# A change to a kernel

A Trainium2 kernel in raw Bass. Each change is traced through the code before it is run; then its result is given, and at the end why.

## The inputs

From the reference program:

~~~python
D_MODEL = 1024
BATCH = 1
SEQ = 1024
DEPTH = 1
SSM_WIDTH = D_MODEL // 2
SSM_GROUP = 16
SSM_GROUPS = SSM_WIDTH // SSM_GROUP
SSM_STATE = 64
SSM_CHUNK_MAX = 512
DT_MIN = 1e-3
DT_MAX = 1e-1
ATTN_HEADS = 8
HEAD_DIM = 64
ATTN_WIDTH = ATTN_HEADS * HEAD_DIM
IDX_HEADS = 8
IDX_DIM = 64
IDX_SCALE = (IDX_HEADS * IDX_DIM) ** -0.5
TOPK_MAX = 256
Q_BLOCK = 128
RMS_EPS = 1e-6
IN_WIDTHS = (
    SSM_WIDTH,
    SSM_WIDTH,
    ATTN_WIDTH,
    HEAD_DIM,
    HEAD_DIM,
    ATTN_WIDTH,
    IDX_HEADS * IDX_DIM,
    IDX_DIM,
    IDX_HEADS,
    D_MODEL,
    D_MODEL,
)
IN_COLS = sum(IN_WIDTHS)
IN_SPLITS = tuple(int(s) for s in np.cumsum(IN_WIDTHS)[:-1])
D_MIX = 2 * D_MODEL
D_ATT = D_MIX // 2
ATT_HEAD_DIM = 64
ATT_HEADS = D_ATT // ATT_HEAD_DIM
ATT_STEPS = 128
DILATIONS = (1, 4, 16)
D_SSM = D_MIX - D_ATT
SSM_HEAD_DIM = 64
SSM_HEADS = D_SSM // SSM_HEAD_DIM
SSM_GROUPS_2 = 2
SSM_STATE_2 = 128
CONV_WIDTH = 4
CHUNK = 128
NORM_EPS = 1e-5
def setup_inputs(seed=0):
    out = dict(first_inputs(seed))
    for name, value in second_inputs(seed + 1).items():
        if name != "x":
            out[name + "_2"] = value
    return out
def setup_inputs(seed=0):
    import zlib
    import numpy as np
    out = dict(_drawn_inputs(seed))
    spreads = {}
    factors = {'norm_g': 8.0,
     'b_mod': 8.0,
     'a_re': 64.0,
     'a_im': 64.0,
     'b_re': 64.0,
     'b_im': 64.0,
     'c_re': 64.0,
     'c_im': 64.0,
     'log_dt': 64.0,
     'b_glu': 50.274,
     'conv_b_2': 3.46,
     'ln_b_2': 2.676}
    for name, (base, spread) in spreads.items():
        noise = np.random.default_rng([zlib.crc32(name.encode()), seed]).standard_normal(out[name].shape)
        drawn = base * np.exp(spread * noise) if base else spread * noise
        out[name] = __import__('jax').numpy.asarray(drawn.astype(out[name].dtype))
    for name, factor in factors.items():
        out[name] = (out[name] * factor).astype(out[name].dtype)
    return out
~~~

## The kernel

This version passes the check below. Parts that the changes do not touch are left out, as marked.

~~~python
from contextlib import ExitStack
import numpy as np
import concourse.bass as bass
from concourse import mybir
F32 = mybir.dt.float32
BF16 = mybir.dt.bfloat16
ALU = mybir.AluOpType
ACT = mybir.ActivationFunctionType
AX_X = mybir.AxisListType.X
P = 128
SEQ = 1024
D = 1024
KD = D // P
NT = SEQ // P
# ... lines 15 to 24 left out
TOPK = 256
IDX_SCALE = 512.0 ** -0.5
# ... lines 27 to 34 left out
BIG = 1.0e30
# ... lines 36 to 41 left out
PI2_B = float(np.float32(0.0019350051879882812))
PI2_C = TWO_PI - PI2_A - PI2_B
SIN_SCALE = 6.2831845
HALF_PI = float(np.float32(np.pi / 2))
# ... lines 46 to 55 left out
CONSTS, NCONST = prefix([
    ("ident", 128), ("tri", 128), ("ones", 128), ("step", 256), ("ahead_fill", 128), ("ahead_big", 128)])
# ... lines 58 to 72 left out
    units[a:a + 16] = [(f"zs{m % 2}", m // 2) for m in range(16)]
    first["zs1"] = a + 1
    return units, first
UNITS, FIRST = unit_plan()
WHOLE = {"small", "qi", "q", "gate0", "gate1"}
SPLIT_LOADS = [n for n in LOADS if n not in WHOLE]
LOW, HIGH = 0, 1
PRODUCTS = ((LOW, HIGH), (HIGH, LOW), (HIGH, HIGH))
WIDE_BANKS = 4
PAIR0 = FIRST["pair0"]
# ... lines 83 to 89 stand in the diff
    return range(start, end)
def unit_bank(u):
    if UNITS[u][0] in ("gb1", "gate0"):
        return 0
    return u % 2 if FIRST["zs0"] <= u < PAIR_END else u % WIDE_BANKS
def bank_before(u):
    for v in range(u - 1, -1, -1):
        if unit_bank(v) == unit_bank(u):
            return v
    return None
def layer_kernel(nc, x, mods, loads, params, consts, rows, alibi, out, x2_dram, gates_dram, q_dram):
    ctx = ExitStack()
    with ctx:
        def sb(name, shape):
            return ctx.enter_context(nc.sbuf_tensor(name, shape, F32))
        def sem(name):
            return ctx.enter_context(nc.semaphore(name))
        W = sb("W", [P, 2, LOADW])
        hT = sb("hT", [P, KD, SEQ])
        arena = sb("arena", [P, 31744])
# ... lines 110 to 112 left out
        ps = ctx.enter_context(nc.psum_tensor("ps", [P, 8, BANK], F32))
        def area(a, n, pattern=None, **k):
            v = arena[:, a:a + n]
            return v.rearrange(pattern, **k) if pattern else v
# ... lines 117 to 121 left out
        def parts(v):
            b = v.bitcast(BF16)
            names = "abc"[:len(v.shape) - 2]
            lead = " ".join(names)
            return b.rearrange(f"p {lead} (n two) -> p {lead} n two", two=2)
        def low(v):
            b = parts(v)
            return b[:, :, LOW] if len(v.shape) == 2 else b[:, :, :, LOW]
        def high(v):
            b = parts(v)
            return b[:, :, HIGH] if len(v.shape) == 2 else b[:, :, :, HIGH]
        def little(n, pattern=None, **k):
            v = small[:, cursor[0]:cursor[0] + n]
# ... lines 135 to 143 stand in the diff
        qT1 = qiT
        gbT = area(0, 8192, "p (f t) -> p f t", f=KD)
        kiT = area(8704, 1024)
        ytile = area(8704, 1024)
        kiT_odd = area(26112, 1024)
        kT1 = area(9728, 1024)
        vw = area(10752, 1024, "p (t c) -> p t c", t=NT)
        U = area(11776, 4096, "p (g c) -> p g c", g=PAIRS)
# ... lines 152 to 157 stand in the diff
        relu_sl = [area(24064 + 1024 * s, 1024) for s in range(2)]
        tmp = [area(28160 + 512 * s, 512) for s in range(4)]
        XR = area(0, 8192, "p (t d) -> p t d", t=NT)
        gate = area(8704, 1024)
        frow = area(9728, 1024)
        bgate = area(24064, 1024)
        BH = area(15872, 1024, "p (r g s q) -> p r g s q", r=2, g=BATCH_PAIRS, s=SUB)
        CE = area(16896, 2048, "p (r g s q) -> p r g s q", r=2, g=BATCH_PAIRS, s=8)
        BT = area(18944, 1024, "p (r g m) -> p r g m", r=2, g=BATCH_PAIRS)
# ... lines 167 to 172 left out
        Z = area(0, 8192, "p (t d) -> p t d", t=NT)
        xs = area(8192, 8192, "p (t d) -> p t d", t=NT)
        mixS = area(8192, 8192, "p (f t) -> p f t", f=KD)
        BTf = area(16384, 2048, "p (g t) -> p g t", g=2)
        CTf = area(18432, 2048, "p (g t) -> p g t", g=2)
        Btok = area(20480, 2048, "p (t g n) -> p t g n", t=NT, g=2)
# ... lines 179 to 188 left out
        YA = area(0, 8192, "p (t d) -> p t d", t=NT)
        pq, pk_high, pk_low = ([area(at_ + 4096 * s, 1024).bitcast(BF16).rearrange("p (h t) -> p h t", h=2)
                                for s in range(2)] for at_ in (16384, 17408, 19456))
        pv_ = [area(18432 + 4096 * s, 1024, "p (t c) -> p t c", t=NT) for s in range(2)]
        mixA = area(16384, 8192, "p (f t) -> p f t", f=KD)
# ... lines 194 to 197 left out
        res = area(0, 8192, "p (t d) -> p t d", t=NT)
# ... lines 199 to 204 left out
        zt = little(1024)
        kT1_odd = zt
        ss = little(8)
        ss2 = little(8)
        ssp = little(64)
        rs = little(8)
        csil = little(8)
        sc1 = little(8)
        shf = little(8)
        gam = little(8)
        half_pi = little(1)
        dts, ard, aid, kk, th, r1, r2 = (little(16) for _ in range(7))
        pw = little(160, "p (r k g) -> p r k g", r=2, k=5)
        coef = little(32, "p (r g) -> p r g", r=2)
        frac = little(16)
        rho = little(16)
        mx = little(8)
        mneg4 = little(4)
        den = little(128)
        rden = little(16)
# ... lines 225 to 230 stand in the diff
        s_con = sem("constants_loaded")
        s_x = [sem(f"x_loaded{h}") for h in range(2)]
        s_modw = [sem(f"modulation_loaded{m}") for m in range(4)]
        s_macc = sem("modulation_summed")
        s_mcol = sem("modulation_turned")
        s_unit = sem("unit_multiplied")
        s_free = sem("unit_evacuated")
        s_v = sem("vector_step")
        s_a = sem("scalar_step")
# ... lines 240 to 246 stand in the diff
        s_high = sem("pair_high_parts")
        s_zero = sem("key_halves_zeroed")
        s_h2 = sem("second_hT_high")
        s_mixh = {n: sem(f"{n}_mix_high") for n in ("ssm", "att")}
        s_csil = sem("silu_c_ready")
        s_ssq = sem("squares_summed")
        s_mean = sem("mean_square_ready")
        s_root = sem("root_ready")
        s_xn = sem("tile_normalised")
        s_xt = sem("tile_transposed")
        s_mod = sem("scale_shift_ready")
        s_htv = sem("hT_written_by_vector")
        s_hta = sem("hT_written_by_scalar")
# ... lines 260 to 262 left out
        s_mask = sem("masks_ready")
# ... lines 264 to 283 left out
        s_spill = [sem(f"gate_stored{i}") for i in range(3)]
# ... lines 285 to 305 left out
        s_nrm = {n: [sem(f"{n}_{w}") for w in ("squares", "mean", "root", "scaled", "transposed", "placed")]
# ... lines 307 to 311 left out
        s_att = [{w: sem(f"att{b}_{w}") for w in ("scores", "biased", "exp", "transposed", "copied", "weighted",
                                                  "read", "yT", "yT_used")} for b in (1, 2)]
        block = ctx.enter_context(nc.Block())
        def unit_end(name):
            return max(u for u, (load, _) in enumerate(UNITS) if load == name) + 1
# ... lines 317 to 321 left out
        def sc_at(i):
            return SC[:, 64 * i * (i + 1):64 * i * (i + 1) + P * (i + 1)]
        def turned(n):
            return n % KD, n // KD
        def mod_weights(m):
            return W[:, m, :] if m < 2 else hT[:, 4 * m - 8:4 * m - 4, :].rearrange("p k t -> p (k t)")
        items1 = [(i, h, i, h) for i in range(NT) for h in range(HEADS1)]
        items2 = [(h, i, i, h) for h in range(HEADS2) for i in range(NT)]
# ... lines 330 to 340 left out
        def _(sp):
            def load(n):
                if n >= 2:
                    sp.wait_ge(s_unit, unit_end(LOADS[n - 2]))
# ... lines 345 to 348 left out
            nc.sync.dma_start(XR0[:, 0:4, :], x[0:512].rearrange("(t p) d -> p t d", p=P)).then_inc(s_x[0], 16)
            nc.sync.dma_start(ck[:], consts).then_inc(s_con, 16)
            nc.sync.dma_start(mod_weights(0), mods[0]).then_inc(s_modw[0], 16)
            nc.sync.dma_start(XR0[:, 4:8, :], x[512:1024].rearrange("(t p) d -> p t d", p=P)).then_inc(s_x[1], 16)
# ... lines 353 to 356 left out
            for n in range(1, len(LOADS)):
# ... lines 358 to 364 left out
                if name == "zb":
                    for slot in range(2):
                        sp.wait_ge(s_qst[slot], 16 * 4)
                    nc.sync.dma_start(qT1.rearrange("p f t -> p (f t)"), q_dram).then_inc(s_qback, 16)
                if name in SPILLED:
                    for u in range(FIRST[name], unit_end(name)):
                        slot, _ = spill_slot(u)
                        at_ = (4 * int(name[2]) + UNITS[u][1] // 2) * SEQ + (UNITS[u][1] % 2) * 512
                        sp.wait_ge(s_free, u + 1)
                        nc.sync.dma_start(gates_dram[int(name[1] == "b"), :, at_:at_ + 512], stage[slot])\
                            .then_inc(s_spill[slot], 16)
        @block.gpsimd
        def _(pool):
            chain = [0]
            def link(ins):
                chain[0] += 1
                ins.then_inc(s_g, 1)
                pool.wait_ge(s_g, chain[0])
            def mult(o, a, b):
                return nc.gpsimd.tensor_tensor(o, a, b, ALU.mult)
            def split(name):
                n = LOADS.index(name)
                pool.wait_ge(s_w[n % 2], 16 * (n // 2 + 1))
                w = W[:, n % 2, :]
                for a in range(0, LOADW, 512):
                    v = w[:, a:a + 512]
                    last = nc.gpsimd.tensor_tensor(low(v), v, high(v), ALU.subtract)
                last.then_inc(s_pack, 1)
                pool.wait_ge(s_pack, SPLIT_LOADS.index(name) + 1)
            nc.gpsimd.memset(kT1[64:128, :], 0.0).then_inc(s_zero, 1)
            nc.gpsimd.memset(kiT[64:128, :], 0.0).then_inc(s_zero, 1)
# ... lines 396 to 403 stand in the diff
                t1, t2 = (area(31368 + 64 * n, 64, "p (g q) -> p g q", g=BATCH_PAIRS) for n in range(2))
                cr = par("cr").rearrange("p (g q) -> p g q", g=PAIRS)[:, gs, :]
                ci = par("ci").rearrange("p (g q) -> p g q", g=PAIRS)[:, gs, :]
                if b:
                    pool.wait_ge(s_yps, b)
                for k in range(5):
                    er = pw[:, 0, k, gs].unsqueeze(2).to_broadcast([P, BATCH_PAIRS, PG])
                    ei = pw[:, 1, k, gs].unsqueeze(2).to_broadcast([P, BATCH_PAIRS, PG])
                    mult(t1, cr, er)
                    link(mult(t2, ci, ei))
                    for half in range(2):
                        rows_, cols = slice(64 * half, 64 * half + 64), slice(PG * half, PG * half + PG)
                        last = nc.gpsimd.tensor_tensor(CE[rows_, 0, :, 3 + k, cols], t1[rows_], t2[rows_], ALU.subtract)
# ... lines 417 to 420 left out
                    for half in range(2):
                        rows_, cols = slice(64 * half, 64 * half + 64), slice(PG * half, PG * half + PG)
                        last = nc.gpsimd.tensor_tensor(CE[rows_, 1, :, 3 + k, cols], t1[rows_], t2[rows_], ALU.subtract)
# ... lines 424 to 428 left out
            def turns(b):
# ... lines 430 to 432 left out
                link(mult(turn, con("step").unsqueeze(1).to_broadcast([P, BATCH_PAIRS, NCH]),
                          frac[:, gs].unsqueeze(2).to_broadcast([P, BATCH_PAIRS, NCH])))
                link(nc.gpsimd.tensor_scalar(sinT, cosT, ROUND, None, ALU.add))
                link(nc.gpsimd.tensor_scalar(sinT, sinT, ROUND, None, ALU.subtract))
                nc.gpsimd.tensor_tensor(sinT, cosT, sinT, ALU.subtract).then_inc(s_turn, 1)
                pool.wait_ge(s_turn, b + 1)
            def gelu_low(b):
                pool.wait_ge(s_ya, b + 1)
                v = yaT[:, b, :]
                nc.gpsimd.tensor_tensor(low(v), v, high(v), ALU.subtract).then_inc(s_yalow, 1)
# ... lines 443 to 454 stand in the diff
            for b, name in ((1, "ga1"), (2, "gb0"), (3, "glu")):
                turns(b)
                output_blocks(b)
                split(name)
                gelu_low(b - 1)
            gelu_low(3)
            split("zb")
            for slot in range(2):
                pool.wait_ge(s_spill[slot], 16 * 8)
            nc.gpsimd.dma_start(mT.rearrange("p f t -> p (f t)"), gates_dram[0]).then_inc(s_back[0], 16)
            for c in range(8):
# ... lines 466 to 471 left out
                nc.gpsimd.tensor_tensor(low(za), za, high(za), ALU.subtract).then_inc(s_comb, 1)
# ... lines 473 to 485 left out
            for slot, times in enumerate((12, 12, 8)):
                pool.wait_ge(s_spill[slot], 16 * times)
            nc.gpsimd.dma_start(gbT.rearrange("p f t -> p (f t)"), gates_dram[1]).then_inc(s_back[1], 16)
            pool.wait_ge(s_att[0]["yT_used"], NT)
# ... lines 490 to 513 left out
            for t in range(NT):
# ... lines 515 to 518 left out
            for m in range(16):
# ... lines 520 to 522 left out
                mult(d, d, cbm[m % 2].unsqueeze(1).to_broadcast([P, 8, CHUNK])).then_inc(s_mt, 1)
# ... lines 524 to 527 left out
            for j in range(8):
                pool.wait_ge(s_free, FIRST[f"pair{j}"] + 8)
                z_ = YA[:, :, j * P:(j + 1) * P]
                t_ = zt.rearrange("p (t c) -> p t c", t=NT)
# ... lines 532 to 536 left out
            pool.wait_ge(s_x2st, 16 * NT)
# ... lines 538 to 542 left out
            for t in range(NT):
                pool.wait_ge(s_ln[5], t + 1)
                nc.gpsimd.dma_start(out[t * P:(t + 1) * P, :], res[:, t, :]).then_inc(s_out, 16)
            pool.wait_ge(s_out, 16 * NT)
        @block.tensor
        def _(pe):
            mm = nc.tensor.matmul
            def operands(name, i):
                whole = name in WHOLE
                w = W[:, LOADS.index(name) % 2, :]
                def weights(steps, k, c0, n):
# ... lines 554 to 561 stand in the diff
                    return KD, [(full, lambda k: csil[:, k:k + 1].to_broadcast([P, P]),
                                 lambda k: weights(KD, k, 0, 512))]
                if name == "small" and i >= 4:
                    return KD, [(slice(j * P, j * P + 72), lambda k, t=4 * (i - 4) + j: acts(hT, k, t * P, P),
                                 lambda k: weights(KD, k, 256, 72)) for j in range(4)]
                if name == "glu":
                    c0 = (i % 2) * 512 + (i // 4) * P
                    h0 = ((i // 2) % 2) * 512
                    return 4, [(full, lambda k: weights(4, k, c0, P), lambda k: acts(yaT, k, h0, 512))]
                if name in ("ao", "bo"):
                    src = zaT if name == "ao" else ybT
                    return 4, [(full, lambda k: weights(4, k, (i // 2) * P, P), lambda k: acts(src, k, half, 512))]
                if name in ("out0", "out1", "zs0", "zs1"):
                    src = mT if name[0] == "o" else hT
                    return KD, [(full, lambda k: acts(src, k, i * P, P), lambda k: weights(KD, k, 0, 512))]
                if name == "dt":
                    return KD, [(slice(t * 16, t * 16 + 16), lambda k, t=t: acts(hT, k, t * P, P),
                                 lambda k: weights(KD, k, 0, 16)) for t in range(NT)]
                if name[:4] == "pair" and i >= 4:
                    return KD, [(slice(j * 256, j * 256 + 256), lambda k, t=2 * (i - 4) + j: acts(hT, k, t * P, P),
                                 lambda k: weights(KD, k, 256, 256)) for j in range(2)]
# ... lines 583 to 586 left out
                return KD, [(full, lambda k: weights(KD, k, (i // 2) * P, P), lambda k: acts(hT, k, half, 512))]
            def unit(u, share=None):
                name, i = UNITS[u]
                n = LOADS.index(name)
                whole = name in WHOLE
                if i == 0 and share != 1:
                    if whole:
# ... lines 594 to 609 left out
                for (cols, lhs, rhs), span in spans:
# ... lines 611 to 613 left out
                    for k in span:
                        left, right = lhs(k), rhs(k)
                        o = ps[:, unit_bank(u), cols]
                        if whole:
# ... lines 618 to 622 left out
                if share != 0:
                    last.then_inc(s_unit, 1)
            def units(name):
                for u in range(FIRST[name], unit_end(name)):
# ... lines 627 to 640 left out
            def attention(sems, items, groups, q_of, k_of, v_of, tiles, filler=None, extra=None):
                pending = []
                def weigh(pend):
                    n, g, b0, nb = pend
                    outer, inner, i, _ = items[n]
# ... lines 646 to 653 left out
                for n in range(len(items) + 1):
                    if n < len(items):
# ... lines 656 to 660 left out
                        for a in range(0, keys, BANK):
                            e = min(a + BANK, keys)
                            for m, k in enumerate(keys_of_part):
# ... lines 664 to 685 left out
            def turn_input(n):
# ... lines 687 to 689 left out
                if n >= 6:
                    pe.wait_ge(s_hta if n % 2 else s_htv, (n - 6) // 2 + 1)
                for j in range(4):
                    last = nc.tensor.transpose(ps[:, 2 + n % 6, j * P:(j + 1) * P],
                                               XR0[:, 4 * half + j, k * P:(k + 1) * P], ident)
# ... lines 695 to 698 left out
            for m in range(4):
                pe.wait_ge(s_macc, m + 1)
                for ct in range(4):
                    last = mm(ps[:, 0, 4 * m + ct:4 * m + ct + 1], mod_sum[m][:, ct * P:(ct + 1) * P], ones[:, 0:1],
# ... lines 703 to 706 left out
            pe.wait_ge(s_htv, 8)
            pe.wait_ge(s_hta, 8)
# ... lines 709 to 711 left out
            pe.wait_ge(s_free, unit_end("qi"))
            n = 0
            for i in range(2, NT):
                for h in range(HEADS1):
                    if n >= 2:
                        pe.wait_ge(s_ixr, n - 1)
                    keys = P * (i + 1)
                    for a in range(0, keys, BANK):
                        e = min(a + BANK, keys)
                        last = mm(ps[:, 4 + 2 * (n % 2) + a // BANK, 0:e - a], qiT[:, h // 2, i * P:(i + 1) * P],
                                  (kiT_odd if h % 2 else kiT)[:, a:e], start=True, stop=True)
                    last.then_inc(s_ixs, 1)
                    if n < 40 and n % 5 in (1, 3):
# ... lines 725 to 731 stand in the diff
                for u in beside(b, 0):
                    unit(u)
                pe.wait_ge(s_bh, b + 1)
                pe.wait_ge(s_bhg, 2 * (b + 1))
                if b:
                    pe.wait_ge(s_ysm, b)
                for r in range(2):
                    for g in range(BATCH_PAIRS):
                        nc.tensor.transpose(ps[:, 4 + r, g * P:(g + 1) * P],
# ... lines 741 to 773 left out
            pe.wait_ge(s_free, unit_end("ao"))
# ... lines 775 to 798 left out
            pe.wait_ge(s_yblow, NT)
# ... lines 800 to 806 left out
            def turn_channels(ct):
# ... lines 808 to 811 left out
                for t in range(NT):
# ... lines 813 to 823 left out
            mm(ps[:, 7, 128:256], ones, adt, start=True, stop=True).then_inc(s_cum, 1)
            def decay_rows(m):
# ... lines 826 to 828 left out
                for h in range(8):
                    a = adt[:, c * 16 + g * 8 + h:c * 16 + g * 8 + h + 1].to_broadcast([P, P])
# ... lines 831 to 858 left out
            for u in range(FIRST["pair0"] + 2, unit_end("pair0")):
# ... lines 860 to 864 left out
            pe.wait_ge(s_free, unit_end("pair0"))
# ... lines 866 to 882 left out
        def _(act):
            A = nc.scalar.activation
            chain = [0]
            def link(ins):
                chain[0] += 1
                ins.then_inc(s_a, 1)
                act.wait_ge(s_a, chain[0])
            def evac(u):
                name, i = UNITS[u]
                act.wait_ge(s_unit, u + 1)
                bank = ps[:, unit_bank(u), :]
                half = slice((i % 2) * 512, (i % 2) * 512 + 512)
                if name == "small" and i < 4:
# ... lines 896 to 898 left out
                    A(even[0:64, half], bank[0:64], ACT.Copy)
                    last = A(odd[64:128, half], bank[64:128], ACT.Copy)
                elif name == "small":
                    last = A(vw[:, 4 * (i - 4):4 * (i - 3), 0:72],
                             bank.rearrange("p (t c) -> p t c", t=4)[:, :, 0:72], ACT.Copy)
                elif name == "qi":
                    last = A(qiT[:, i // 2, half], bank, ACT.Copy)
                elif name == "xa":
# ... lines 907 to 910 left out
                    for s in range(SUB):
                        for j in range(4):
                            last = A(U[32 * s:32 * s + 32, 4 * (i // 2) + j, :], tokens[32 * j:32 * j + 32, s, :], ACT.Copy)
# ... lines 914 to 917 left out
                elif name == "glu":
# ... lines 919 to 923 left out
                    last = A(tmp[w % 4], bank, ACT.Sigmoid if i % 2 else ACT.Identity, bias=b)
                elif name in SPILLED:
                    slot, times = spill_slot(u)
                    if times:
                        act.wait_ge(s_spill[slot], 16 * times)
                    last = A(stage[slot], bank, ACT.Sigmoid)
                elif name in ("ao", "bo", "out0", "out1"):
                    c = {"ao": 8, "bo": 24, "out0": 40, "out1": 48}[name] + i
                    act.wait_ge(s_comb, max(c - 3, 8))
                    last = A(tmp[i % 4], bank, ACT.Copy)
                elif name == "q":
                    if i >= 2:
                        act.wait_ge(s_qst[i % 2], 16 * (i // 2))
                    last = A(q_stage[i % 2], bank, ACT.Copy, scale=-ATTN_SCALE)
                elif name[:4] == "gate":
                    r = int(name[4])
                    last = A(gate[:, 512 * r:512 * r + 512], bank, ACT.Copy)
                elif name == "dt":
                    last = A(dtr, bank[:, 0:128], ACT.Copy)
                elif name[:3] == "xbc":
# ... lines 944 to 946 left out
                    last = A(raw[ct % 2][:, 3 + (i % 2) * 512:3 + (i % 2) * 512 + 512], bank, ACT.Copy)
                elif name in ("zs0", "zs1"):
                    last = A(Z[:, i, int(name[2]) * 512:int(name[2]) * 512 + 512], bank, ACT.Silu)
                elif name[:4] == "pair":
# ... lines 951 to 955 left out
                    if i < 4:
                        for h in range(2):
                            own, other = slice(64 * h, 64 * h + 64), slice(64 - 64 * h, 128 - 64 * h)
                            if i < 2:
                                last = A(pq[j % 2][own, h, half], bank[own], ACT.Copy, scale=-ATTN_SCALE)
                            else:
                                A(pk_high[j % 2][own, h, half], bank[own], ACT.Copy)
                                last = A(pk_high[j % 2][other, h, half], bank[own], ACT.Copy)
                        last.then_inc(s_high, 1)
                        return
                    else:
# ... lines 967 to 969 left out
                        A(pv_[j % 2][:, ts_, :], b2[:, :, 0:P], ACT.Copy)
                        A(zt.rearrange("p (t c) -> p t c", t=NT)[:, ts_, :], b2[:, :, P:2 * P], ACT.Tanh, scale=0.5)
                        last = A(YA[:, ts_, j * P:(j + 1) * P], b2[:, :, P:2 * P], ACT.Copy, scale=0.5)
                last.then_inc(s_free, 1)
            def evacs(name):
                for u in range(FIRST[name], unit_end(name)):
                    evac(u)
            def high_tiles(dst, gains, made, done):
                for n in range(16):
                    act.wait_ge(made, n + 1)
                    k, half = turned(n)
                    A(high(dst[:, k, half * 512:half * 512 + 512]), ps[:, 4 + n % 4, :], ACT.Copy,
                      scale=gains[:, k:k + 1]).then_inc(done, 1)
            def pair_squares(j):
# ... lines 984 to 986 left out
                for t in range(NT):
                    last = A(pair_squared[t], YA[:, t, j * P:(j + 1) * P], ACT.Square,
                             accum_out=ssp[:, t * 8 + j:t * 8 + j + 1])
                last.then_inc(s_nrm["att"][0], 1)
            def attention(sems, items, groups, tiles, extra=None):
                for n in range(len(items) + 1):
                    if n < len(items):
# ... lines 994 to 999 left out
                        A(t, t, ACT.Exp, bias=mneg4[:, n % 4:n % 4 + 1], scale=-1.0,
                          accum_out=den[:, (outer % 2) * 8 + inner:(outer % 2) * 8 + inner + 1]).then_inc(sems["exp"], 1)
# ... lines 1002 to 1005 left out
            for half in range(2):
                act.wait_ge(s_x[half], 16)
                if half:
                    act.wait_ge(s_ssq, 1)
                for t in range(4):
                    last = A(square_junk[t], XR0[:, 4 * half + t, :], ACT.Square,
                             accum_out=ss[:, 4 * half + t:4 * half + t + 1])
                last.then_inc(s_ssq, 1)
                act.wait_ge(s_mean, half + 1)
                A(rs[:, 4 * half:4 * half + 4], rs[:, 4 * half:4 * half + 4], ACT.Sqrt).then_inc(s_root, 1)
            A(dts, par("ldt"), ACT.Exp).then_inc(s_prm, 1)
            act.wait_ge(s_mod, 1)
# ... lines 1018 to 1025 stand in the diff
            A(r1, ard, ACT.Exp)
            A(rho, ard, ACT.Exp, scale=4.0).then_inc(s_prm, 1)
            A(th, th, ACT.Sin)
            A(r2, r2, ACT.Sin, scale=-1.0, bias=half_pi).then_inc(s_prm, 1)
            for n in range(6 * HEADS1):
                keys = P * (2 + n // HEADS1 + 1)
                act.wait_ge(s_ixs, n + 1)
                if n >= 2:
                    act.wait_ge(s_ixa, n - 1)
                b = 4 + 2 * (n % 2)
                A(relu_sl[n % 2][:, 0:keys], ps[:, b:b + 2, :].rearrange("p a b -> p (a b)")[:, 0:keys], ACT.Relu,
                  scale=IDX_SCALE).then_inc(s_ixr, 1)
# ... lines 1038 to 1040 left out
            for b in range(4):
                act.wait_ge(s_turn, b + 1)
                link(A(cosT, sinT, ACT.Abs))
                A(cosT, cosT, ACT.Sin, scale=-SIN_SCALE, bias=half_pi)
                A(sinT, sinT, ACT.Sin, scale=SIN_SCALE).then_inc(s_trig, 1)
# ... lines 1046 to 1050 left out
                for r in range(2):
                    A(BT[:, r].rearrange("p g m -> p (g m)"), ps[:, 4 + r, :], ACT.Copy)
                A(TP.rearrange("p g m -> p (g m)"), ps[:, 6, :], ACT.Copy).then_inc(s_ste, 1)
# ... lines 1054 to 1080 left out
            for t in range(NT + 1):
                if t < NT:
                    evac(FIRST["out1"] + t)
                if t >= 1:
                    act.wait_ge(s_comb, 48 + t)
                    A(hT[:, t - 1, :], XR[:, t - 1, :], ACT.Square, accum_out=ss[:, t - 1:t]).then_inc(s_x2n[0], 1)
                    act.wait_ge(s_x2n[1], t)
                    A(rs[:, t - 1:t], rs[:, t - 1:t], ACT.Sqrt).then_inc(s_x2n[2], 1)
            for n in range(16):
                act.wait_ge(s_xt2, n + 1)
                k, half = turned(n)
                A(high(hT[:, k, half * 512:half * 512 + 512]), ps[:, 4 + n % 4, :], ACT.Copy)\
# ... lines 1093 to 1095 left out
            link(A(dtv, dtv, ACT.Exp, scale=-1.0))
# ... lines 1097 to 1110 left out
            act.wait_ge(s_x2st, 16 * NT)
            act.wait_ge(s_cum, 1)
            A(cst, ps[:, 7, 0:128], ACT.Copy)
# ... lines 1114 to 1117 left out
            def gated_squares(m):
# ... lines 1119 to 1121 left out
                A(squared, Z[:, m // 2, (m % 2) * 512:(m % 2) * 512 + 512], ACT.Square,
                  accum_out=ssp[:, m:m + 1]).then_inc(s_nrm["ssm"][0], 1)
# ... lines 1124 to 1137 left out
            for u in range(FIRST["pair0"] + 2, unit_end("pair0")):
# ... lines 1139 to 1150 left out
            for t in range(NT):
                act.wait_ge(s_free, len(UNITS) - 3 + t // 2)
                A(hT[:, t, :], res[:, t, :], ACT.Copy, accum_out=ss[:, t:t + 1]).then_inc(s_ln[0], 1)
                act.wait_ge(s_ln[1], t + 1)
                A(hT[:, t, :], res[:, t, :], ACT.Square, bias=nmu[:, t:t + 1],
                  accum_out=ss2[:, t:t + 1]).then_inc(s_ln[2], 1)
# ... lines 1157 to 1159 left out
        def _(dve):
            chain = [0]
            V = nc.vector
            def link(ins):
                chain[0] += 1
                ins.then_inc(s_v, 1)
                dve.wait_ge(s_v, chain[0])
# ... lines 1167 to 1173 left out
            def low_parts(j, i):
# ... lines 1175 to 1178 left out
                for h in range(2):
                    own, other = slice(64 * h, 64 * h + 64), slice(64 - 64 * h, 128 - 64 * h)
                    if i < 2:
                        last = V.scalar_tensor_tensor(pq[j % 2][other, h, half], bank[own], -ATTN_SCALE,
                                                      pq[j % 2][own, h, half], ALU.mult, ALU.subtract)
                    else:
                        for to in (own, other):
                            last = V.tensor_tensor(pk_low[j % 2][to, h, half], bank[own],
                                                   pk_high[j % 2][own, h, half], ALU.subtract)
                last.then_inc(s_free, 1)
            def attention(sems, items, groups, tiles, bias_of, close, extra=None):
# ... lines 1190 to 1196 left out
                for n in range(len(items) + 3):
                    if n < len(items):
# ... lines 1199 to 1202 left out
                        V.tensor_tensor_reduce(tiles["sbuf"][n % 2][:, 0:keys],
                                               ps[:, 2:4, :].rearrange("p a b -> p (a b)")[:, 0:keys], bias_of(items[n]),
                                               1.0, BIG, ALU.add, ALU.min,
# ... lines 1206 to 1210 left out
                    if n >= 3 and items[n - 3][1] == 7:
# ... lines 1212 to 1215 left out
                        close(outer, ps[:, 6 + outer % 2, :].rearrange("p (a d) -> p a d", a=8),
                              r8.unsqueeze(2).to_broadcast([P, 8, DH]))
# ... lines 1218 to 1220 left out
            def modulation(m):
                dve.wait_ge(s_modw[m], 16)
                w = mod_weights(m).rearrange("p (k n) -> p k n", k=KD)
                link(V.tensor_scalar(mod_sum[m], w[:, 0, :], csil[:, 0:1], None, ALU.mult))
                for k in range(1, KD):
                    ins = V.scalar_tensor_tensor(mod_sum[m], w[:, k, :], csil[:, k:k + 1], mod_sum[m], ALU.mult, ALU.add)
                    if k < KD - 1:
# ... lines 1228 to 1230 left out
            def normalise(half):
# ... lines 1232 to 1236 left out
                for t in range(4 * half, 4 * half + 4):
                    V.tensor_scalar(XR0[:, t, :], XR0[:, t, :], rs[:, t:t + 1], None, ALU.mult).then_inc(s_xn, 1)
            modulation(0)
            normalise(0)
            modulation(1)
            normalise(1)
            modulation(2)
            modulation(3)
            dve.wait_ge(s_mcol, 1)
            V.tensor_tensor(shf, ps[:, 0, 0:8], par("bshift"), ALU.add)
            link(V.tensor_tensor(sc1, ps[:, 0, 8:16], par("bscale"), ALU.add))
            V.scalar_tensor_tensor(sc1, sc1, 1.0, par("normg"), ALU.add, ALU.mult).then_inc(s_mod, 1)
            dve.wait_ge(s_mod, 1)
# ... lines 1250 to 1256 stand in the diff
            link(mult(aid, par("ai"), dts))
            link(V.tensor_scalar(kk, aid, 1.0 / TWO_PI, None, ALU.mult))
            link(V.tensor_scalar(kk, kk, ROUND, None, ALU.add))
            link(V.tensor_scalar(kk, kk, ROUND, None, ALU.subtract))
            link(V.scalar_tensor_tensor(th, kk, -PI2_A, aid, ALU.mult, ALU.add))
            link(V.scalar_tensor_tensor(th, kk, -PI2_B, th, ALU.mult, ALU.add))
            link(V.scalar_tensor_tensor(th, kk, -PI2_C, th, ALU.mult, ALU.add))
            link(V.tensor_scalar(th, th, 3.1415925, -3.1415925, ALU.min, ALU.max))
            link(V.tensor_scalar(frac, th, SUB / TWO_PI, None, ALU.mult))
            link(V.tensor_scalar(kk, frac, ROUND, None, ALU.add))
            link(V.tensor_scalar(kk, kk, ROUND, None, ALU.subtract))
            V.tensor_tensor(frac, frac, kk, ALU.subtract)
# ... lines 1269 to 1275 left out
            for k, (a, b) in ((2, (1, 1)), (3, (2, 1)), (4, (2, 2))):
# ... lines 1277 to 1280 left out
                V.tensor_tensor(pw[:, 0, k, :], r1, r2, ALU.subtract)
# ... lines 1282 to 1286 left out
            link(V.tensor_scalar(kk, pw[:, 0, 1, :], 1.0, None, ALU.subtract))
# ... lines 1288 to 1292 left out
            link(V.tensor_tensor(th, th, aid, ALU.subtract))
            mult(coef[:, 0, :], r1, dts)
            mult(coef[:, 1, :], th, dts).then_inc(s_prv, 1)
            dve.wait_ge(s_prv, 2)
            bb = area(30728, 512, "p (r g q) -> p r g q", r=2, g=PAIRS)
            t256 = area(28672, 512, "p (r g q) -> p r g q", r=2, g=PAIRS)
            br = par("br").rearrange("p (g q) -> p g q", g=PAIRS)
            bi = par("bi").rearrange("p (g q) -> p g q", g=PAIRS)
            co = [coef[:, r, :].unsqueeze(2).to_broadcast([P, PAIRS, PG]) for r in range(2)]
            mult(t256[:, 0], br, co[0])
            link(mult(t256[:, 1], bi, co[1]))
            link(V.tensor_tensor(bb[:, 0], t256[:, 0], t256[:, 1], ALU.subtract))
# ... lines 1305 to 1317 stand in the diff
                    link(V.match_replace(sc_at(i), mx, sc_at(i), TAKEN))
                    if r == TOPK // 8 - 1:
                        V.tensor_scalar(sc_at(i), sc_at(i), TAKEN_LIMIT, BIG, ALU.is_gt, ALU.mult).then_inc(s_mask, 1)
            chosen = 0
            n = 0
            for i in range(2, NT):
                for h in range(HEADS1):
                    keys = P * (i + 1)
                    dve.wait_ge(s_ixr, n + 1)
                    w = vw[:, i, 64 + h:65 + h]
                    if h == 0:
                        V.tensor_scalar(sc_at(i), relu_sl[n % 2][:, 0:keys], w, None, ALU.mult).then_inc(s_ixa, 1)
                    else:
                        dve.wait_ge(s_ixa, n)
                        V.scalar_tensor_tensor(sc_at(i), relu_sl[n % 2][:, 0:keys], w, sc_at(i), ALU.mult,
# ... lines 1333 to 1338 left out
                diag = sc_at(i)[:, P * i:P * (i + 1)]
                link(V.tensor_tensor(diag, diag, con("ahead_fill"), ALU.add))
            link(V.memset(SC[:, 0:3 * P], 0.0))
            V.tensor_copy(sc_at(0), con("ahead_big"))
            link(V.tensor_copy(sc_at(1)[:, P:2 * P], con("ahead_big")))
            for b in range(4):
# ... lines 1345 to 1348 left out
                for s in range(SUB):
                    k = 3 - s
                    er = pw[:, 0, k, gs].unsqueeze(2).to_broadcast([P, BATCH_PAIRS, PG])
                    ei = pw[:, 1, k, gs].unsqueeze(2).to_broadcast([P, BATCH_PAIRS, PG])
                    for r in range(2):
                        mult(t1, bb[:, r, gs], er)
                        link(mult(t2, bb[:, 1 - r, gs], ei))
                        for half in range(2):
                            rows_, cols = slice(64 * half, 64 * half + 64), slice(PG * half, PG * half + PG)
                            last = V.tensor_tensor(BH[rows_, r, :, s, cols], t1[rows_], t2[rows_],
                                                   ALU.add if r else ALU.subtract)
# ... lines 1360 to 1363 left out
                choose(chosen, chosen + CHOSEN[b][0])
                chosen += CHOSEN[b][0]
# ... lines 1366 to 1377 left out
                link(V.tensor_tensor(gi, by_pair(rot_a), by_pair(rot_b), ALU.subtract))
                for g in range(BATCH_PAIRS):
                    d0 = rho[:, BATCH_PAIRS * b + g:BATCH_PAIRS * b + g + 1].to_broadcast([P, NCH])
# ... lines 1381 to 1386 left out
                link(mult(gr, gr, by_pair(sinT)))
                link(V.tensor_tensor(gi, gi, gr, ALU.add))
                V.tensor_tensor(gr, by_pair(rot_a), by_pair(rot_b), ALU.subtract).then_inc(s_hout, 1)
                choose(chosen, chosen + CHOSEN[b][1])
                chosen += CHOSEN[b][1]
                dve.wait_ge(s_yps, b + 1)
                for g in range(BATCH_PAIRS):
                    q = BATCH_PAIRS * b + g
                    last = V.scalar_tensor_tensor(U[:, q, :], U[:, q, :], par("dskip")[:, q:q + 1],
# ... lines 1396 to 1401 stand in the diff
                if i >= 2:
                    dve.wait_ge(s_att[0]["yT"], i - 1)
                y = ytile[:, (i % 2) * 512:(i % 2) * 512 + 512]
                mult(y.rearrange("p (a d) -> p a d", a=8), o, r).then_inc(s_att[0]["read"], 1)
                if i >= 1:
                    gate_rows(i - 1)
            def gate_rows(i):
                dve.wait_ge(s_att[0]["yT"], i + 1)
                v = ybT[:, :, i * P:(i + 1) * P]
# ... lines 1411 to 1413 left out
                V.tensor_tensor(low(v), v, high(v), ALU.subtract).then_inc(s_yblow, 1)
            attention(s_att[0], items1, groups1, at1, lambda it: sc_at(it[2]), close1)
            gate_rows(7)
            def split_out(name):
# ... lines 1418 to 1421 left out
                V.tensor_tensor(low(w), w, high(w), ALU.subtract).then_inc(s_pack, 1)
            for i in range(16):
# ... lines 1424 to 1427 left out
                V.tensor_tensor(low(m), m, high(m), ALU.subtract).then_inc(s_mlow, 1)
            dve.wait_ge(s_free, unit_end("gate1"))
# ... lines 1430 to 1432 left out
            for t in range(NT):
# ... lines 1434 to 1442 left out
            for n in range(16):
                dve.wait_ge(s_h2, n + 1)
                k, half = turned(n)
                v = hT[:, k, half * 512:half * 512 + 512]
                V.tensor_tensor(low(v), ps[:, 4 + n % 4, :], high(v), ALU.subtract).then_inc(s_ht2, 1)
            for s in range(2):
                link(V.memset(raw[s][:, 0:3], 0.0))
            dve.wait_ge(s_free, unit_end("dt"))
            link(V.tensor_tensor(by_chunk(dtr), by_chunk(dtr), par("dtb").unsqueeze(1).to_broadcast([P, NT, 16]),
# ... lines 1452 to 1456 left out
            link(mult(by_chunk(adt), by_chunk(dtv), aexp.unsqueeze(1).to_broadcast([P, NT, 16])))
# ... lines 1458 to 1482 left out
            V.tensor_tensor(dte, ps[:, 7, 128:256], cst, ALU.subtract).then_inc(s_dtv, 1)
# ... lines 1484 to 1486 left out
            def per_head(v, m, w=DH):
                at_ = (m // 2) * 16 + (m % 2) * 8
                return v[:, at_:at_ + 8].unsqueeze(2).to_broadcast([P, 8, w])
            def decay_inputs(m):
# ... lines 1491 to 1495 left out
                link(V.tensor_tensor(d, ps[:, 2:4, :].rearrange("p a (h l) -> p (a h) l", h=4),
                                     per_head(cst, m, CHUNK), ALU.subtract))
# ... lines 1498 to 1503 left out
            for m in range(16):
# ... lines 1505 to 1509 left out
                link(mult(heads(yt2), heads(x_), par("dskip2")[:, g * 8:g * 8 + 8].unsqueeze(2).to_broadcast([P, 8, DH])))
# ... lines 1511 to 1521 left out
            def norm_rows(src, dst, gains, sems, high_done, count, parts_, between=()):
                dve.wait_ge(sems[0], count)
                link(V.tensor_reduce(ss, ssp[:, 0:NT * parts_].rearrange("p (t j) -> p t j", t=NT), AX_X, ALU.add))
                norm_scale((sems[0], count), sems[1], (sems[2], 1), NORM_EPS)
                for t in range(NT):
# ... lines 1527 to 1529 left out
                for n in range(16):
# ... lines 1531 to 1533 left out
                    V.scalar_tensor_tensor(low(v), ps[:, 4 + n % 4, :], gains[:, k:k + 1], high(v),
                                           ALU.mult, ALU.subtract).then_inc(sems[5], 1)
# ... lines 1536 to 1569 left out
            for u in range(FIRST["wo0"], len(UNITS)):
                name, i = UNITS[u]
                j = int(name[2])
                dve.wait_ge(s_unit, u + 1)
# ... lines 1574 to 1583 left out
def arrange(inputs):
# ... lines 1585 to 1648 left out
    for name, v in (("ident", np.eye(P)), ("tri", r[:, None] <= r[None, :]), ("ones", 1.0),
                    ("step", np.arange(NCH)[None, :]), ("ahead_fill", ahead * CAUSAL_FILL), ("ahead_big", ahead * BIG)):
# ... lines 1651 to 1653 left out
    alibi = np.stack([d, np.where(times > 0, -np.log(np.maximum(times, 1)), BIG)]).astype(np.float32)
    return {"x": a["x"][0], "mods": mods, "loads": loads, "params": params, "consts": consts, "rows": rows, "alibi": alibi}
def kernel(**inputs):
# ... lines 1657 to 1667 left out
    x2 = nc.dram_tensor("x2_scratch", (NT, P, D), _mybir.dt.float32, kind="Internal").ap()
    gates = nc.dram_tensor("gates_scratch", (2, P, KD * SEQ), _mybir.dt.float32, kind="Internal").ap()
# ... lines 1670 to 1673 left out
~~~

## The check

Each version is built for the chip and then run in the instruction-level simulator with its race detector on. The run must end, and the outputs must be finite and agree with the reference within bounds. A version can fail by a data race, a semaphore race, a deadlock, NaN or inf, wrong values, a read of memory that it has not written, or a refusal by the build. The simulator fills memory that was never written with NaN and refuses most reads of bytes that still belong to an earlier tile. The race detector takes semaphore waits and drains, with what follows from them, as order. Queue order serves between TensorE's matmuls and transposes, except in the row-tile case below; on another engine it does not order a compute instruction's write after an earlier compute instruction's read, whatever the distance. It also counts as data races, when nothing orders them, two engines on one PSUM bank and 32-partition quadrant, reads included; two matmuls from different row tiles of one tiling mode into one bank and quadrant; and two Pool instructions in which different Q7 cores both read or both write the same 16 partitions, the cores being counted from each operand's start partition. A wait on an engine's compute instruction covers its earlier compute instructions. Most reads of SBUF or PSUM bytes last written under another tensor's name are refused, padding included.

## Change 1, to the kernel above

~~~diff
--- before.py
+++ after.py
@@ -83,7 +83,8 @@
 PAIR_END = FIRST["wo0"]
 SPILLED = ("ga0", "ga1", "gb0", "gb1")
 BESIDE = ((1, 1, 3), (5, 1, 3), (5, 1, 3), (4, 0, 3))
-CHOSEN = ((40, 4), (14, 3), (11, 3), (9, 3))
+CHOSEN = ((36, 4), (10, 2), (8, 2), (2, 0))
+COUNTED = (5, 6, 7)
 def beside(b, place):
     start = FIRST["za"] + sum(sum(n) for n in BESIDE[:b]) + sum(BESIDE[b][:place])
     end = FIRST["glu"] if place == 3 else start + BESIDE[b][place]
@@ -135,9 +136,10 @@
             cursor[0] += n
             return v.rearrange(pattern, **k) if pattern else v
         ident, tri, ones = con("ident"), con("tri"), con("ones")
-        mod_sum = [area(19968 + 512 * m, 512) for m in range(4)]
-        square_junk = [area(22016 + 1024 * t, 1024) for t in range(4)]
-        XR0 = area(11776, 8192, "p (t d) -> p t d", t=NT)
+        mod_sum = [area(28672 + 512 * m, 512) for m in range(4)]
+        square_junk = [area(24064 + 512 * t, 512).bitcast(BF16) for t in range(4)]
+        XR0 = area(0, 8192, "p (t d) -> p t d", t=NT)
+        h_whole = [area(11776 + 1024 * k, 1024) for k in range(4)] + [area(19968 + 1024 * k, 1024) for k in range(4)]
         SC = area(0, 4608)
         qiT = area(4608, 4096, "p (f t) -> p f t", f=4)
         yaT = qiT
@@ -152,6 +154,8 @@
         mT = area(11776, 8192, "p (f t) -> p f t", f=KD)
         zaT = area(19968, 4096, "p (f t) -> p f t", f=4)
         ybT = zaT
+        flags = area(30208, 1024)
+        running = area(8704, 1024)
         q_stage = [area(27136 + 512 * s, 512) for s in range(2)]
         stage = [area(8704, 512), area(9216, 512), area(31232, 512)]
         zbT = area(24064, 4096, "p (f t) -> p f t", f=4)
@@ -225,6 +229,7 @@
         dtr, dtv, adt, cst, ecs, dte, ctot = (little(128) for _ in range(7))
         pair_squared = [dtr, dtv, adt, cst, ecs, dte, ctot, little(128)]
         aexp = little(16)
+        sign3, rank3, digits3, trial3, count3, hit3 = (little(4)[:, 0:3] for _ in range(6))
         nmu = little(8)
         s_w = [sem(f"weights_loaded{i}") for i in range(2)]
         s_par = sem("params_loaded")
@@ -240,7 +245,8 @@
         s_g = sem("gpsimd_step")
         s_pack = sem("load_split")
         s_x2n = [sem(f"second_input_{w}") for w in ("squares", "mean", "root")]
-        s_hlow = sem("first_hT_split")
+        s_hhigh = sem("first_hT_high")
+        s_hlow = sem("first_hT_low")
         s_yalow = sem("gelu_split")
         s_yblow = sem("gated_rows_split")
         s_mlow = sem("mixed_rows_split")
@@ -396,8 +402,6 @@
             nc.gpsimd.memset(kT1_odd[0:64, :], 0.0).then_inc(s_zero, 1)
             nc.gpsimd.memset(kiT_odd[0:64, :], 0.0).then_inc(s_zero, 1)
             pool.wait_ge(s_prv, 3)
-            pool.wait_ge(s_htv, 8)
-            pool.wait_ge(s_hta, 8)
             link(nc.gpsimd.memset(CE[:], 0.0))
             def output_blocks(b):
                 gs = slice(BATCH_PAIRS * b, BATCH_PAIRS * (b + 1))
@@ -443,12 +447,6 @@
                 pool.wait_ge(s_yalow, b + 1)
             split("xa")
             output_blocks(0)
-            pool.wait_ge(s_unit, unit_end("q"))
-            for k in range(2 * KD):
-                v = hT[:, k // 2, (k % 2) * 512:(k % 2) * 512 + 512]
-                last = nc.gpsimd.tensor_tensor(low(v), v, high(v), ALU.subtract)
-            last.then_inc(s_hlow, 1)
-            pool.wait_ge(s_hlow, 1)
             split("za")
             turns(0)
             split("ga0")
@@ -554,8 +552,7 @@
                     v = w.rearrange("p (k n) -> p k n", k=steps)[:, k, c0:c0 + n]
                     return v if whole else parts(v)
                 def acts(tile, k, t0, n):
-                    v = tile[:, k, t0:t0 + n]
-                    return v if whole else parts(v)
+                    return h_whole[k][:, t0:t0 + n] if whole else parts(tile[:, k, t0:t0 + n])
                 half = (i % 2) * 512
                 full = slice(0, 512)
                 if name[:4] == "gate":
@@ -725,7 +722,7 @@
                         unit(FIRST["q"] + n // 5, n % 5 // 2)
                     n += 1
             pe.wait_ge(s_ixr, n)
-            pe.wait_ge(s_hlow, 1)
+            pe.wait_ge(s_hlow, KD)
             units("xa")
             pe.wait_ge(s_free, unit_end("xa"))
             for b in range(4):
@@ -1018,8 +1015,12 @@
             for n in range(1, 16, 2):
                 k, half = turned(n)
                 act.wait_ge(s_xt, n + 1)
-                A(hT[:, k, half * 512:half * 512 + 512], ps[:, 2 + n % 6, :], ACT.Identity, scale=sc1[:, k:k + 1],
+                A(h_whole[k][:, half * 512:half * 512 + 512], ps[:, 2 + n % 6, :], ACT.Identity, scale=sc1[:, k:k + 1],
                   bias=shf[:, k:k + 1]).then_inc(s_hta, 1)
+            act.wait_ge(s_htv, 8)
+            act.wait_ge(s_hta, 8)
+            for k in range(KD):
+                A(high(hT[:, k, :]), h_whole[k], ACT.Copy).then_inc(s_hhigh, 1)
             evacs("small")
             evacs("qi")
             act.wait_ge(s_prv, 1)
@@ -1250,7 +1251,7 @@
             for n in range(0, 16, 2):
                 k, half = turned(n)
                 dve.wait_ge(s_xt, n + 1)
-                V.tensor_scalar(hT[:, k, half * 512:half * 512 + 512], ps[:, 2 + n % 6, :], sc1[:, k:k + 1],
+                V.tensor_scalar(h_whole[k][:, half * 512:half * 512 + 512], ps[:, 2 + n % 6, :], sc1[:, k:k + 1],
                                 shf[:, k:k + 1], ALU.mult, ALU.add).then_inc(s_htv, 1)
             dve.wait_ge(s_prm, 1)
             mult(ard, par("ar"), dts)
@@ -1305,13 +1306,15 @@
             mult(t256[:, 0], bi, co[0])
             link(mult(t256[:, 1], br, co[1]))
             link(V.tensor_tensor(bb[:, 1], t256[:, 0], t256[:, 1], ALU.add))
-            dve.wait_ge(s_hta, 8)
             link(V.memset(BH[:], 0.0))
             for r in range(2):
                 last = V.memset(Gs[r][:], 0.0)
             last.then_inc(s_prv, 1)
             dve.wait_ge(s_prv, 3)
-            choice = [(i, r) for i in range(2, NT) for r in range(TOPK // 8)]
+            for k in range(KD):
+                dve.wait_ge(s_hhigh, k + 1)
+                V.tensor_tensor(low(hT[:, k, :]), h_whole[k], high(hT[:, k, :]), ALU.subtract).then_inc(s_hlow, 1)
+            choice = [(i, r) for i in range(2, COUNTED[0]) for r in range(TOPK // 8)]
             def choose(start, end):
                 for i, r in choice[start:end]:
                     link(V.max(mx, sc_at(i)))
@@ -1396,6 +1399,45 @@
                                                   ps[:, 4 + g // 2, (g % 2) * NCH:(g % 2 + 1) * NCH], ALU.mult, ALU.add)
                 last.then_inc(s_ysm, 1)
             choose(chosen, len(choice))
+            I32 = mybir.dt.int32
+            junk = flags.bitcast(BF16)
+            for slot in range(2):
+                dve.wait_ge(s_spill[slot], 16 * 8)
+            def count_at_least(b, level):
+                n = P * (COUNTED[b] + 1)
+                return V.tensor_scalar(junk[:, 0:n], sc_at(COUNTED[b]), level, None, ALU.is_ge, ALU.add,
+                                       accum_out=count3[:, b:b + 1])
+            for b in range(3):
+                last = count_at_least(b, 0.0)
+            link(last)
+            link(V.tensor_scalar(hit3, count3, float(TOPK), None, ALU.is_ge))
+            V.tensor_scalar(sign3, hit3, 2.0, -1.0, ALU.mult, ALU.add)
+            for b, i in enumerate(COUNTED):
+                n = P * (i + 1)
+                last = V.tensor_scalar(rank3[:, b:b + 1], hit3[:, b:b + 1], float(2 * TOPK - 1 - n), float(n - TOPK + 1),
+                                       ALU.mult, ALU.add)
+            link(last)
+            for b, i in enumerate(COUNTED):
+                V.tensor_scalar(sc_at(i), sc_at(i), sign3[:, b:b + 1], None, ALU.mult)
+            link(V.memset(digits3, 0.0))
+            for bit in range(30, -1, -1):
+                link(V.tensor_scalar(trial3.bitcast(I32), digits3.bitcast(I32), 1 << bit, None, ALU.bitwise_or))
+                for b in range(3):
+                    last = count_at_least(b, trial3[:, b:b + 1])
+                link(last)
+                link(V.tensor_tensor(hit3, count3, rank3, ALU.is_ge))
+                link(V.copy_predicated(digits3, hit3.bitcast(I32), trial3))
+            for b, i in enumerate(COUNTED):
+                n = P * (i + 1)
+                s_, f_, c_ = sc_at(i), flags[:, 0:n], running[:, 0:n]
+                link(V.tensor_scalar(s_, s_, digits3[:, b:b + 1], sign3[:, b:b + 1], ALU.subtract, ALU.mult))
+                link(V.tensor_scalar(c_, s_, 0.0, None, ALU.is_gt, ALU.add, accum_out=count3[:, b:b + 1]))
+                V.tensor_scalar(rank3[:, b:b + 1], count3[:, b:b + 1], -1.0, float(TOPK), ALU.mult, ALU.add)
+                link(V.tensor_scalar(f_, s_, 0.0, None, ALU.is_equal))
+                link(V.tensor_tensor_scan(c_, ones[:, 0:1].to_broadcast([P, n]), f_, 0.0, ALU.mult, ALU.add))
+                link(V.scalar_tensor_tensor(f_, c_, rank3[:, b:b + 1], f_, ALU.is_le, ALU.mult))
+                link(V.scalar_tensor_tensor(s_, s_, 0.0, f_, ALU.is_gt, ALU.add))
+                V.tensor_scalar(s_, s_, 0.0, BIG, ALU.is_equal, ALU.mult).then_inc(s_mask, 1)
             dve.wait_ge(s_mask, 6)
             dve.wait_ge(s_comb, 24)
             def close1(i, o, r):
~~~

### Trace

1. The diff in order.
 - CHOSEN shrinks to ((36,4),(10,2),(8,2),(2,0)); COUNTED = (5,6,7) is new.
 - mod_sum moves to 28672..30719, square_junk to 24064..26111 as bf16 views of 512 words, XR0 to 0..8191. h_whole is 11776..15871 and 19968..24063.
 - flags is 30208..31231, running is 8704..9727.
 - Six [P,3] smalls are carved from little(4). Semaphore s_hhigh is new, and s_hlow now counts to 8.
 - Pool loses its waits on s_htv and s_hta before memset CE, and loses the hT low split with its s_unit wait.
 - PE: acts reads h_whole for whole loads; the wait becomes s_hlow >= KD.
 - ScalarE writes h_whole, then high(hT). VectorE writes h_whole, then low(hT); it drops its s_hta wait before memset BH.
 - choose covers rows 2..4; rows 5..7 use a bitwise search for the threshold.

2. Does CHOSEN match its list? choice has 3·32 = 96 entries. The sums are 40+12+10+2 = 64, and the remaining 32 run in the score loop. Rows 2..4 lie in order, so row 2 (0..31), row 3 (32..63) and row 4 (64..95) are all ready after the score loop. Closed.

3. Is h_whole clear of XR0 and the first tenants? XR0 now occupies 0..8191, h_whole 11776..15871 and 19968..24063; square_junk begins at 24064 and mod_sum at 28672. CE (16896..18943), BH (15872..16895) and BT (18944..19967) fall exactly between the h_whole halves. So memset CE and memset BH no longer overlap XR0 (formerly 11776..19967), which accounts for the removed waits. U (11776..15871) overlaps h_whole[0..3]; ScalarE writes U in evac of "xa", after PE waited s_hlow >= 8, so the low-part reads are complete. Whole-load readers "small", "qi" and "q" must also be finished.

4. Are they finished? PE issues q units during the index scores, before xa. xa matmuls follow q in PE program order, matmuls complete in program order, and the evac waits on s_unit of xa. That covers the earlier reads. zaT (19968..24063) and mT come later still. Gate0 and gate1 are handled by their own branch with csil. Closed for h_whole.

5. XR0 at 0..8191 overlaps SC (0..4607) and qiT (4608..8703). The qi evac writes qiT after s_unit of a qi unit, which follows PE's waits s_htv >= 8 and s_hta >= 8, and the transposes reading XR0 precede it. SC is first written by VectorE after s_ixr, later still. ScalarE squares read XR0 and VectorE scales it; s_ssq and s_mean order these. kiT (8704) and its Pool memset at the start touch 8704..9727, outside XR0. kT1 is 9728..10751, vw 10752..11775; kiT_odd is 26112..27135, just above square_junk's end at 26111. Closed.

6. square_junk as bf16: 512 words hold 1024 bf16 elements, matching the 1024-wide input. The low-precision write is junk, with accum_out in fp32 ss. Four tiles are reused for the two halves, and ScalarE waits s_ssq >= 1 before reuse. relu_sl (24064..26111) is written by ScalarE after its own s_ixs waits. Those reach PE index matmuls, which follow the transposes, which follow s_xn, which follows s_root and so the squares. Closed.

7. mod_sum at 28672..30719. t256 is 28672..29183; bb is 30728..31239. tmp occupies 28160..30207 and is used from glu. PE reads mod_sum before s_mcol, and VectorE waits on that before t256. Pool's t1,t2 sit at 31368 and up. W and hT: mod_weights(2) and (3) use hT[:,0:8]; high(hT) is written after s_hta and s_htv, following s_mod and VectorE's modulation. ScalarE waited s_mod >= 1, after all modulation. Closed.

8. ScalarE's high parts: it waits s_htv 8 and s_hta 8, then emits eight increments of s_hhigh. VectorE's low writes come after s_prv >= 3. s_prv comes from VectorE (coef makes 2, BH/Gs memset the third), and coef needs s_prm from ScalarE. ScalarE issues the high parts before evacs("small") and its exp/sin. PE's small units need only h_whole. No cycle: VectorE waits on s_prm steps that follow evacs qi, and PE units in small and qi require s_w loads, s_htv/s_hta, s_mod and ScalarE's earlier evacuations, but neither s_prv nor s_hlow. Splitting of "xa" needs Pool, which waits s_prv 3. Closed.

9. Are hT readers ordered with the new low parts? VectorE waits s_hhigh >= k+1, and PE waits s_hlow >= 8; s_hlow covers the high writes by transitivity. Later readers za, ga and so on follow on PE. Closed.

10. flags at 30208..31231 against bb at 30728..31239, stage[2] at 31232 and tmp ending at 30207. bb's readers are VectorE BH products in batches 0..3, whose completion is linked and comes before the search. flags ends at 31231, so stage[2] is clear. Are Pool turns or params placed in 30208..30727? The lines naming other areas there (167..172, 194..204) are left out. par lives elsewhere in unprinted lines. No printed tenant other than mod_sum touches those bytes.

11. running at 8704..9727 equals stage[0] and stage[1], kiT and ytile. Is every spill from these slots finished? VectorE waits s_spill[slot] >= 16·8. Pool waits 12,12,8 before reading all spilled gates, giving 32 units: slots 0 and 1 each take 12. Pool also waits 16·8 on slots 0,1 before reading back gates_dram[0], so the first 16 units (ga0, ga1) use only slots 0,1, eight each. The remaining 16 then spread 4,4,8. Can a gb0 or gb1 unit put data in slot 0 or 1 before or during the search? PE multiplies gb0 and later units beside batches, and ScalarE's act.wait_ge(s_spill[slot], 16*times) with times = 8 allows the ninth use as soon as the eighth store ends.

12. Old code helps fix this: ytile at 8704 is written by close1 after s_comb >= 24. The combination steps 0..23 belong to za/ao after the gates, and spill_slot is unprinted. BESIDE sums are 5,9,9,7 = 30, covering za (8 units), ga0 and ga1 (16), and six gb0 units; then place 3 for batch 3 runs to glu, finishing gb0 or gb1. A split where early gb units use only slot 2 would give it eight uses in gb0, and the last eight (gb1) would use slots 0 and 1, four each. The loop order `("ga1"),("gb0"),("glu")` followed by split("zb") puts gb1 after glu. zb's load of qT1 waits s_qst, not spills.

13. Under that split, would gb1 evacuations write stage[0] while VectorE uses running? Pool's order is split("glu"), gelu_low(2), gelu_low(3), split("zb"), and its next waits are s_spill 16·8 on the slots, before the c loop and lines left out. The later 12,12,8 wait follows s_comb work. If gb1 is multiplied after zb, its ScalarE evacuation could follow comb steps. Lines 1054..1080 hold ScalarE's order. ScalarE's "ao" evacuation waits s_comb >= max(c−3, 8), and ao comes before the search's end only if comb steps do not depend on the search.

14. The new running writes happen before `dve.wait_ge(s_comb, 24)`. The printed wait of 16·8 is met by the eighth store, not the twelfth. Does a gb1 evacuation fall in between? Scheduling of gb1 is in unprinted lines. The 8-count coinciding with Pool's own wait and a slot sequence 8,8 then 4,4,8 leaves four further writes per slot that nothing printed orders against running, because the search waits for neither 12 nor s_comb. Counter-evidence: slot 2 exists precisely because something holds kiT/ytile bytes, and PE attention 1 takes its keys from kT1 and kT1_odd, not kiT. ytile is used through all of attention 1, during which fillers may evacuate gb units into slot 2; that explains slot 2: units evacuated during attention 1 use slot 2 (eight), with the first four per slot of gb going out earlier. So slots 0,1 take ga0, ga1 and gb0 = 24 units = 12 each, and slot 2 takes gb1 = 8. This corrects step 12: gb0 is split before glu and gb1 is the attention filler.

15. With that, BESIDE gives za 8, ga0 8, ga1 8, gb0 8 = 32 before glu, and gb0 writes slots 0,1 as uses 9..12. PE issues them by batch 3 place 3, `end = FIRST["glu"]`. Does VectorE's search follow their stores? The search follows s_yps >= 4 and last choose; a wait of 8 uses per slot leaves gb0's last stores and ScalarE evacuations unordered. However, PE's place-3 units of batch 3 come beside the last batch, and ScalarE's evac of gb0 writes stage[0] at 8704. running's first write comes after 31 passes of counting, long in time, but the detector takes only waits and drains as order here. No printed VectorE wait between covers the twelfth store's DMA read of stage. This turns on whether the order of loads is za, ga0, ga1, gb0; Pool's split sequence za, ga0, ga1, gb0, glu, zb confirms it.

16. Remaining operands: bitwise_or on int32 bitcasts with an immediate 1<<bit is the raw-bit form the Trainium skill describes as exact. Counts to 1024 are fp32 in accum_out; junk is bf16, 0/1 exact. flags f_ and bf16 junk alias with same-engine linked waits. sign3's write is covered by the later link.

17. Weighing: numerics and deadlock checks close. The riskiest access is running over stage slots 0 and 1, with a wait of 8 where the slots serve 12 stores. The forecast is a data race between VectorE's scan or is_gt write and a gb0 stage store, possible through the printed waits though its unit placement is partly unprinted.

Verdict before the run: it fails with a data race (chance of passing: 42 in 100).

### Result

The version failed with a data race.

~~~text
RaceCondition: Single-core race (core 0)
WRITE(arena) without proper synchronization with prior op WRITE(arena) which is DVE instruction #600, but this WRITE is only synchronized with DVE instructions through #595.
Prior Instruction I-16589 : DVE TensorScalarPtr wait:S[gate_stored1]>=128 out=[dt.bfloat16@arena_set+60416:[[63488, 128], [1, 768]], dt.float32@small_set+2693:[[2816, 128], [1, 1]]] in=[dt.float32@arena_set+1920:[[31744, 128], [1, 768]], 0] op0=AluOpType.is_ge reverse0=False op1=AluOpType.add reverse1=False apply_transpose=False is_tensor_scalar_addr=False is_scalar_tensor_tensor=False is_tensor_tensor_scan=False negate_second_output=False 
Current Instruction I-16590 : DVE TensorScalarPtr out=[dt.bfloat16@arena_set+60416:[[63488, 128], [1, 896]], dt.float32@small_set+2694:[[2816, 128], [1, 1]]] in=[dt.float32@arena_set+2688:[[31744, 128], [1, 896]], 0] op0=AluOpType.is_ge reverse0=False op1=AluOpType.add reverse1=False apply_transpose=False is_tensor_scalar_addr=False is_scalar_tensor_tensor=False is_tensor_tensor_scan=False negate_second_output=False 
~~~

## Trying a fix

The message names two neighbouring VectorE counts. Prior I-16589 writes 768 bf16 flags from arena element 60416 (word 30208), with its count at small 2693; current I-16590 writes 896 from the same start, with its count at 2694. They are rows 5 and 6. The added `count_at_least` gives every row the same `junk`, and only the last of three calls is linked, so the current write is ordered through #595 only, not after #600. A link on each count orders the writes; three separate rows need 1344 words and `flags` has 1024. The bit loop has the same slip. Separately, `running` lies over `stage[0]` and `stage[1]`, whose stores reach 12 by Pool's `(12, 12, 8)`, while the search waits for 8; the last four are likely gb0's.

~~~diff
--- before.py
+++ after.py
@@ -1403,5 +1403,5 @@
             junk = flags.bitcast(BF16)
             for slot in range(2):
-                dve.wait_ge(s_spill[slot], 16 * 8)
+                dve.wait_ge(s_spill[slot], 16 * 12)
             def count_at_least(b, level):
                 n = P * (COUNTED[b] + 1)
@@ -1409,6 +1409,5 @@
                                        accum_out=count3[:, b:b + 1])
             for b in range(3):
-                last = count_at_least(b, 0.0)
-            link(last)
+                link(count_at_least(b, 0.0))
             link(V.tensor_scalar(hit3, count3, float(TOPK), None, ALU.is_ge))
             V.tensor_scalar(sign3, hit3, 2.0, -1.0, ALU.mult, ALU.add)
@@ -1424,6 +1423,5 @@
                 link(V.tensor_scalar(trial3.bitcast(I32), digits3.bitcast(I32), 1 << bit, None, ALU.bitwise_or))
                 for b in range(3):
-                    last = count_at_least(b, trial3[:, b:b + 1])
-                link(last)
+                    link(count_at_least(b, trial3[:, b:b + 1]))
                 link(V.tensor_tensor(hit3, count3, rank3, ALU.is_ge))
                 link(V.copy_predicated(digits3, hit3.bitcast(I32), trial3))
~~~

Each count now completes before the next one writes `junk`, at the start and in all 31 bit passes. The final loop already links its reuses of `flags` and `running`. Waiting for 12 stores also keeps `running` behind the last use of slots 0 and 1. The new risk is deadlock if a left-out line gives those slots to gb1, which likely runs during attention in slot 2. An unseen tenant of `flags` is a smaller risk. Chance of passing: 77 in 100.

The patched version passed the check.

The run confirms the linked counts and that waiting for 12 stores does not deadlock; it was not run on a chip. The links cure the reported overlap and add two waits in each of 32 rounds. Separate bytes would also serve, with two rows in `flags` and one in `running`. That gb0 makes the last four stores rests on left-out lines, and no run tested the wait for 12 alone.

## Why change 1 failed

The race detector decides the case: VectorE queue order does not order overlapping writes, so each needs a wait that covers the one before it, or an explicit drain between them. The kernel before the change had no `junk`, and it linked the `V.max` and `V.match_replace` calls of `choose`. No instruction reads the junk values before `flags` is rewritten after links, and the accumulator columns differ, so the reported pair would likely change no result on a chip.

The trace in hindsight. The outcome was reached by a wrong cause: steps 11 to 15 and 17 chose `running` against the gate stores. Step 16 passed over the reported pair with "flags f_ and bf16 junk alias with same-engine linked waits"; only the third of each three counts is linked. Step 15 says "31 passes of counting"; there are 32, one at 0.0 and 31 bits. The slot argument rested on the unprinted `spill_slot` and on a guess about unit placement. The first run neither confirms nor refutes it, as it stopped at the first two counts. The patched version closes that doubt by waiting `16 * 12`, but a version with only the junk fixed was not run.

To carry over. When instructions on VectorE write scratch, even scratch whose values nothing reads, check that no two of them without a wait or an explicit drain between them write the same bytes, because a link on the last one orders none of them against each other.
